# A change to a kernel

A Trainium2 kernel in Tile. Each change is traced through the code before it is run; then its result is given, and at the end why.

## The inputs

From the reference program:

~~~python
D_MODEL = 1024
BATCH = 1
SEQ = 1024
DEPTH = 1
CHUNK = 64
HEAD_DIM = 64
N_HEADS_A = 8
N_HEADS_B = 8
D_A = N_HEADS_A * HEAD_DIM
D_B = N_HEADS_B * HEAD_DIM
D_MIX = D_A + D_B
N_LEFT_CHUNKS = 8
BAND_CHUNKS = N_LEFT_CHUNKS + 1
REL_CLIP = 128
Q_BLOCK = 128
D_FF = 2816
CONV_WIDTH = 3
LN_EPS = 1e-5
DEEPNORM_ALPHA = (2.0 * DEPTH) ** 0.25
DEEPNORM_BETA = (8.0 * DEPTH) ** -0.25
PROJ_COLS = 3 * D_A + N_HEADS_A + 3 * D_B
SPLITS = (D_A, 2 * D_A, 3 * D_A, 3 * D_A + N_HEADS_A,
          3 * D_A + N_HEADS_A + D_B, 3 * D_A + N_HEADS_A + 2 * D_B)
GRID_W = 64
CTX_LEN = 256
N_MIXERS = 3
EPS = 1e-6
D_FF_2 = 4 * D_MODEL
N_DIRS = 2
GLA_HEADS = 4
GLA_DK = D_MODEL // 2
GLA_DV = D_MODEL
GLA_HK = GLA_DK // GLA_HEADS
GLA_HV = GLA_DV // GLA_HEADS
GLA_IN = 2 * GLA_DK + 2 * GLA_DV
GLA_GATE_RANK = 16
GLA_TAU = 16.0
GLA_CHUNK = 64
MLSTM_HEADS = 4
MLSTM_INNER = 2 * D_MODEL
MLSTM_HD = MLSTM_INNER // MLSTM_HEADS
MLSTM_QKV_BLOCK = 4
MLSTM_CONV = 4
MLSTM_CHUNK = 64
def setup_inputs(seed=0):
    out = dict(first_inputs(seed))
    for name, value in second_inputs(seed + 1).items():
        if name != "x":
            out[name + "_2"] = value
    return out
def setup_inputs(seed=0):
    import zlib
    import numpy as np
    out = dict(_drawn_inputs(seed))
    spreads = {}
    factors = {'rel_bias': 5.62,
     'conv_b': 5.966,
     'ctx_2': 3.249,
     'c_ctx_2': 5.108,
     'ada_b_2': 3.26,
     'norm1_g_2': 7.005,
     'norm2_g_2': 19.476,
     'gla_b_a_2': 5.903,
     'gla_g_head_2': 8.0,
     'final_g_2': 7.728}
    for name, (base, spread) in spreads.items():
        noise = np.random.default_rng([zlib.crc32(name.encode()), seed]).standard_normal(out[name].shape)
        drawn = base * np.exp(spread * noise) if base else spread * noise
        out[name] = jnp.asarray(drawn.astype(out[name].dtype))
    for name, factor in factors.items():
        out[name] = (out[name] * factor).astype(out[name].dtype)
    return out
~~~

## The kernel

This version passes the check below. Parts that the changes do not touch are left out, as marked.

~~~python
from collections import deque
from contextlib import ExitStack
import numpy as np
import concourse.bass as bass
import concourse.tile as tile
from concourse import mybir
from concourse.masks import make_identity
F32 = mybir.dt.float32
F32R = mybir.dt.float32r
BF16 = mybir.dt.bfloat16
AF = mybir.ActivationFunctionType
ALU = mybir.AluOpType
PSUM = bass.MemoryType.PSUM
P = 128
D = 1024
T = 1024
NT = T // P
KD = D // P
# ... lines 19 to 22 left out
DFF = 2816
NCH = DFF // P
NMLP = 4096 // P
# ... lines 26 to 28 left out
CTXL = 256
HV = 256
QSC = 128.0 ** -0.5
TAU = 16.0
def drain(gen):
    for _ in gen:
        pass
def merge(gens):
    live = [[g, float(total), 0.0] for g, total in gens]
    while live:
        s = min(live, key=lambda e: e[2] / e[1])
        try:
            s[2] += next(s[0]) or 1.0
        except StopIteration:
            live.remove(s)
def build(tc, I, out, dbg=None, stop=None):
    nc = tc.nc
    PE, ACT, DVE, POOL, SP = nc.tensor, nc.scalar, nc.vector, nc.gpsimd, nc.sync
    ctx = ExitStack()
    def pool(stack, name, bufs, **kw):
        return stack.enter_context(tc.tile_pool(name=name, bufs=bufs, **kw))
    const = pool(ctx, "const", 1)
    actp = pool(ctx, "act", 1)
    rawp = pool(ctx, "wraw", 4)
    wp = pool(ctx, "wsplit", 4)
    banks = {}
    def set_banks(st, n, plan):
        banks.clear()
# ... lines 57 to 72 stand in the diff
            DVE.tensor_tensor(out=l, in0=raw, in1=h, op=ALU.subtract)
        else:
            ACT.activation(h, raw, AF.Identity, scale=scale)
            DVE.scalar_tensor_tensor(out=l, in0=raw, scalar=scale, in1=h, op0=ALU.mult, op1=ALU.subtract)
    def wlist(name):
        a = I[name]
        n = int(np.prod(a.shape[:-2]))
        if len(a.shape) == 4:
            a = a.rearrange("a b p n -> (a b) p n")
        return [a[i] for i in range(n)]
    def w_get(ap, n=P):
        m = ap.shape[-1] // 2
        out = []
        for i in range(2):
            r = rawp.tile([P, m], F32, tag="raw", name="raw")
            SP.dma_start(out=r, in_=ap[:, i * m:i * m + m])
            h = wp.tile([P, m], F32R, tag="wh", name="wh")
            l = wp.tile([P, m], F32R, tag="wl", name="wl")
            split(r, h, l)
            out += [(h[:, c:c + n], l[:, c:c + n]) for c in range(0, m, n)]
        return out
    def mm3(o, ah, al, bh, bl, first, last):
        PE.matmul(out=o, lhsT=ah, rhs=bh, start=first, stop=False)
        PE.matmul(out=o, lhsT=ah, rhs=bl, start=False, stop=False)
        PE.matmul(out=o, lhsT=al, rhs=bh, start=False, stop=last)
# ... lines 98 to 101 left out
    cs = const.tile([P, 16], F32, name="cs")
    convc = const.tile([P, 2 * NCH, 4], F32, name="convc")
    m2d = tc.dram_tile([P, D], F32, name="m2d")
    m5d = tc.dram_tile([P, D], F32, name="m5d")
    def ada(v, c0, n, ar, ac):
        accs = [ac.tile([P, n], F32, tag="acc", name="ada_acc")]
        if v < 2:
            accs.append(ac.tile([P, n], F32, tag="acc2", name="ada_acc2"))
# ... lines 110 to 117 left out
                    x = ac.tile([P, n], F32, tag="prod", name="ada_prod", bufs=2)
# ... lines 119 to 143 left out
    def attention_phase():
        st = ExitStack()
# ... lines 146 to 189 left out
        zt = f1.tile([P, NT * 8], F32, name="zt")
# ... lines 191 to 210 left out
            r = rawp.tile([P, 512], F32, tag="raw", name="raw")
# ... lines 212 to 216 left out
        for k in range(KD):
            r = pp.tile([P, T], F32, tag="P", name="xraw")
# ... lines 219 to 230 left out
            kc = slice(k % 4 * P, k % 4 * P + P)
            for half in range(2):
                c = slice(half * 512, half * 512 + 512)
                mm3(pq[half], qh[:, kc], ql[:, kc], hi[:, k, c], lo[:, k, c], k == 0, k == KD - 1)
                mm3(pk[half], kh[:, kc], kl[:, kc], hi[:, k, c], lo[:, k, c], k == 0, k == KD - 1)
        identb = f1.tile([P, P], BF16, name="identb")
        maskb = f1.tile([P, P], BF16, name="maskb")
        for t, n in ((cs, "cs"), (convc, "conv"), (ng, "norms"), (adab, "ada_b_p"), (ghead, "ghead")):
            SP.dma_start(out=t, in_=I[n])
        make_identity(nc, ident)
        DVE.tensor_copy(out=identb, in_=ident)
        POOL.memset(maskb, 0.0)
        POOL.affine_select(out=maskb, in_=maskb, pattern=[[-1, P]], compare_op=ALU.is_ge, fill=BIG, base=0, channel_multiplier=1)
        POOL.memset(ones, 1.0)
        sel8 = f1.tile([64, 8], F32R, name="sel8")
        selt = f1.tile([64, 8], F32, name="selt")
        DVE.tensor_copy(out=selt, in_=ident[0:64, 0:8])
        DVE.tensor_copy(out=selt[32:64], in_=ident[32:64, 32:40])
        DVE.tensor_copy(out=sel8, in_=selt)
        bf = f1.tile([8, 1], F32, name="bf")
        SP.dma_start(out=bf, in_=I["b_forget"])
# ... lines 252 to 254 left out
        cums = f1.tile([64, T], F32R, name="cums")
        def forget_sums():
            fa = pp.tile([P, T], F32, tag="P", name="fa")[0:8]
            fb = pp.tile([P, T], F32, tag="P", name="fb")[0:8]
            POOL.memset(cums.bitcast(F32), 0.0)
            for half in range(2):
                c = slice(half * 512, half * 512 + 512)
# ... lines 262 to 268 stand in the diff
            ACT.activation(fa, fa, AF.Exp, scale=-1.0)
            ACT.activation(fa, fa, AF.Ln, bias=1.0)
            DVE.tensor_tensor(out=fb, in0=fb, in1=fa, op=ALU.subtract)
            DVE.tensor_tensor_scan(out=fa, data0=ones[0:8].to_broadcast([8, T]), data1=fb, initial=0.0, op0=ALU.mult, op1=ALU.add)
            ACT.copy(cums[0:8], fa)
            DVE.tensor_tensor(out=cums[32:40], in0=fa, in1=cums[0:8], op=ALU.subtract)
        bias = {}
        def make_bias(h):
            bt = bp.tile([P, T], F32, tag="bias", name="bias")
            if h >= 8:
                for half in range(2):
                    c = slice(half * 512, half * 512 + 512)
                    psum = acc("S")
                    PE.matmul(out=psum, lhsT=sel8[:, h - 8:h - 7].to_broadcast([64, P]), rhs=cums[:, c], start=True, stop=True)
                    ACT.copy(bt[:, c], psum)
            else:
                SP.dma_start(out=bt[:, 0:640], in_=I["relb"][h])
                POOL.tensor_scalar(out=bt[:, 0:640], in0=bt[:, 0:640], scalar1=-1.0, scalar2=0.0, op0=ALU.mult, op1=ALU.add)
                POOL.memset(bt[0:64, 576:640], BIG)
                POOL.memset(bt[64:128, 0:64], BIG)
            bias[h] = bt
        Pt = {}
        yacc = {}
        def keys(h, t):
            return 0 if h >= 8 else max(0, t - 4)
        def stage_qk(h, j, i):
# ... lines 295 to 297 left out
            rows = slice(0, 64) if h % 2 == 0 else slice(64, 128)
# ... lines 299 to 301 left out
            Pm = pp.tile([P, T], F32, tag="P", name="P")
# ... lines 303 to 305 left out
            for n, (c0, c1) in enumerate(zip(cuts, cuts[1:])):
                S = acc("S", c1 - c0)
                kc = slice(k0 * P + c0, k0 * P + c1)
                PE.matmul(out=S, lhsT=X[:, tq], rhs=Y[:, kc], start=True, stop=False)
                diag = h >= 8 and c1 == W
                PE.matmul(out=S, lhsT=X[rows, tq], rhs=Dk[rows, kc], start=False, stop=not diag)
                if diag:
                    PE.matmul(out=S[:, c1 - c0 - P:c1 - c0], lhsT=identb, rhs=maskb, start=False, stop=True)
                DVE.tensor_tensor_reduce(out=Pm[:, c0:c1], in0=S, in1=bias[h][:, b0 + c0:b0 + c1], scale=1.0,
                                         scalar=BIG if n == 0 else mx[:, 3:4], op0=ALU.add, op1=ALU.min,
                                         accum_out=mx[:, 0:1] if c1 == W else mx[:, 3:4])
            ACT.activation(Pm[:, 0:W], Pm[:, 0:W], AF.Exp, bias=mx[:, 0:1], scale=-1.0, accum_out=mx[:, 1:2])
            DVE.reciprocal(out=mx[:, 2:3], in_=mx[:, 1:2])
            POOL.tensor_scalar(out=Pm[:, 0:W], in0=Pm[:, 0:W], scalar1=mx[:, 2:3], scalar2=0.0, op0=ALU.mult, op1=ALU.add)
            Pt[h, t] = Pm
        def items(h, j):
# ... lines 322 to 327 left out
            for kb, qs in [(kb, (0, 1)) for kb in full] + [(kb, (i,)) for kb, i in part]:
                n = P * len(qs)
                if used + n > 512:
                    grans.append((cur, used))
                    cur, used = [], 0
                cur.append((kb, qs, used))
                used += n
            grans.append((cur, used))
            return grans
        def stage_t(h, j, gran):
            cur, used = gran
            tp = acc("ptp")
            for kb, qs, off in cur:
# ... lines 341 to 347 stand in the diff
            DVE.tensor_tensor(out=pl[:, 0:used], in0=tp[:, 0:used], in1=ph[:, 0:used], op=ALU.subtract)
# ... lines 349 to 355 stand in the diff
                lhsT = V[kb][:, h % 4].rearrange("p a d -> p (a d)")
                w = P * len(qs)
                o = yps[:, qs[0] * P:qs[0] * P + w]
                for m, part in enumerate(pt):
                    PE.matmul(out=o, lhsT=lhsT, rhs=part[:, off:off + w], start=(first and n == 0 and m == 0),
                              stop=(last and n == len(cur) - 1 and m == 1))
        def stage_y(h, j):
            yps = yacc.pop((h, j))
            p, r, c = h // 2, (h % 2) * 64, slice(j * 256, j * 256 + 256)
            rows = slice(r, r + 64)
            tmp = sm.tile([64, 256], F32, tag="ytmp", name="ytmp", bufs=2)
            ACT.copy(tmp, yps[64:128])
            y = sm.tile([P, 256], F32, tag="ysum", name="ysum", bufs=2)
            DVE.tensor_tensor(out=y[rows], in0=yps[0:64], in1=tmp, op=ALU.add)
            if p < 7 or stop == "attn":
                SP.dma_start(out=ydram[p][rows, c], in_=y[rows])
            else:
                kk = (p + 4) % 8
                split(y[rows], hi[rows, kk, c], lo[rows, kk, c])
        vdone = [0]
        feed = [iter(())]
        def need_v(n):
            while vdone[0] < n:
                next(feed[0])
        pend = deque()
        pvdone = [0]
        def pv_next():
            cur, g, pt, first, last = pend.popleft()
            need_v(8 * (cur[0] // 4) + 2 * cur[1] + 2)
            stage_pv(*cur, g, pt, first, last)
            if last:
# ... lines 387 to 400 left out
        def attn():
            for n, cur in enumerate(units):
                yield from ahead(2 * n + AHEAD + 1)
                grans = items(*cur)
                for gi, g in enumerate(grans):
                    pt = stage_t(*cur, g)
                    pend.append((cur, g, pt, gi == 0, gi == len(grans) - 1))
                    if gi == 0:
                        yield from ahead(2 * n + AHEAD + 2)
# ... lines 410 to 424 left out
        def projections(p):
            if p % 2 == 0:
                while pvdone[0] < 8 * p:
                    yield 300
                for c in v_proj(p // 2):
                    vdone[0] += 1
                    yield c
                if p == 0:
                    forget_sums()
# ... lines 434 to 440 stand in the diff
        mod = modulation()
        def some(gen, n):
            for _ in range(n):
                try:
                    yield next(gen)
                except StopIteration:
                    return
        def split_y(p):
            kk = (p + 4) % 8
# ... lines 450 to 456 stand in the diff
                    while pvdone[0] < 8 * i + 8:
                        yield 1
                    split_y(i)
                    yield 1
        for p in range(8):
            feed[0] = projections(p)
            merge([(some(mod, 13), 13), (until_pair(), attn_cost(p)), (feed[0], 20801 * ((p % 2 == 0) + (p < 7)) + 1), (split_ys(p), 6)])
        return st
    st = attention_phase()
    if stop == "attn":
        for p in range(8):
            for c in (slice(0, 512), slice(512, T)):
                r = rawp.tile([P, 512], F32, tag="raw", name="raw")
                SP.dma_start(out=r, in_=ydram[p][:, c])
                SP.dma_start(out=dbg["y"][(p + 4) % 8][:, c], in_=r)
# ... lines 472 to 475 left out
    resp = pool(ctx, "res", 1)
    res = [resp.tile([P, D], F32, name=f"res{t}") for t in range(NT)]
    small = pool(ctx, "small", 4)
    x2d = [tc.dram_tile([P, D], F32, name=f"x2d{t}") for t in range(NT)]
    hd = [tc.dram_tile([P, D], F32, name=f"hd{t}") for t in range(NT)]
    s0d = tc.dram_tile([8, P, HV], F32, name="s0d")
    def toks(t):
        return slice(t * P, t * P + P)
    def rstd_of(v, eps, scale=1.0):
        t = small.tile([P, 2], F32, tag="rstd", name="rstd")
        DVE.tensor_scalar(out=t[:, 0:1], in0=v, scalar1=scale, scalar2=eps, op0=ALU.mult, op1=ALU.add)
        POOL.tensor_tensor(out=t[:, 1:2], in0=t[:, 0:1], in1=mhalf, op=ALU.pow)
# ... lines 488 to 500 stand in the diff
        ss = small.tile([P, 1], F32, tag="ss", name="ss")
        ACT.activation(junk, r, AF.Square, accum_out=ss)
        return rstd_of(ss, eps, 1.0 / n)
    def transposed(src, t, hi_t=None, lo_t=None, full=None, scale=None, shift=None, use="xtp"):
        hi_t = hi if hi_t is None else hi_t
        lo_t = lo if lo_t is None else lo_t
        for b in range(2):
# ... lines 508 to 514 stand in the diff
                    k = 4 * b + j
                    ACT.activation(full[:, k, :], tp[:, j * P:j * P + P], AF.Identity, bias=shift[:, k:k + 1], scale=scale[:, k:k + 1])
                o = full[:, 4 * b:4 * b + 4, :]
            h = hi_t[:, 4 * b:4 * b + 4, toks(t)]
            if full is None:
                ACT.copy(h, o)
            else:
                POOL.tensor_scalar(out=h, in0=o, scalar1=1.0, scalar2=0.0, op0=ALU.mult, op1=ALU.add)
            DVE.tensor_tensor(out=lo_t[:, 4 * b:4 * b + 4, toks(t)], in0=o, in1=h, op=ALU.subtract)
    def bcast(dst, name, row=0):
        a = I[name]
        SP.dma_start(out=dst, in_=a[row:row + 1, :].to_broadcast([P, D]))
    def square_product(wname, wo, done, scale=None, ks=range(KD)):
        W = I[wname]
        for half in range(2):
            ws = []
            for k in ks:
                r = wo.tile([P, 512], F32, tag="raw", name="woraw", bufs=2)
                SP.dma_start(out=r, in_=W[k, half])
                h = wo.tile([P, 512], F32R, tag="h", name="woh")
                l = wo.tile([P, 512], F32R, tag="l", name="wol")
                split(r, h, l, None if scale is None else scale[:, k:k + 1])
                ws.append((h, l))
            for t in range(NT):
                psum = acc("sq")
                for i, k in enumerate(ks):
                    mm3(psum, hi[:, k, toks(t)], lo[:, k, toks(t)], *ws[i], i == 0, i == KD - 1)
# ... lines 542 to 547 left out
    def gate_weights():
# ... lines 549 to 551 left out
        SP.dma_start(out=ba, in_=I["b_a"])
        for d in range(2):
            r = rawp.tile([96, 512], F32, tag="raw", name="a2raw")
            for i in range(3):
                SP.dma_start(out=r[32 * i:32 * i + 32], in_=I["a2"][:, d, :])
            ACT.copy(a2s[:, d, :], r)
            DVE.tensor_tensor(out=a2s[32:64, d, :], in0=r[32:64], in1=a2s[32:64, d, :], op=ALU.subtract)
    def low_rank(hs, ht, c0, n):
# ... lines 560 to 566 stand in the diff
    def gates(hs, h, c0, n, e, with_q):
        m = n // P
        ts = slice(c0 // P, c0 // P + m)
        t12, eq, ek = [], [], []
        for d in range(2):
            b = ba[:, 4 * d + h:4 * d + h + 1]
            z = acc("z", n)
            PE.matmul(out=z, lhsT=a2s[:, d, h * P:h * P + P], rhs=hs[:, c0:c0 + n], start=True, stop=True)
# ... lines 575 to 578 left out
            DVE.tensor_scalar(out=t2, in0=z, scalar1=b, scalar2=0.0, op0=ALU.add, op1=ALU.min)
            t12.append((t1, t2))
        for t1, t2 in t12:
            ACT.activation(t1, t1, AF.Ln, bias=1.0)
        for d, (t1, t2) in enumerate(t12):
            DVE.tensor_tensor(out=t2, in0=t2, in1=t1, op=ALU.subtract)
            for t in range(m):
                DVE.tensor_tensor_scan(out=t1[:, toks(t)], data0=ones.to_broadcast([P, P]), data1=t2[:, toks(t)], initial=0.0, op0=ALU.mult, op1=ALU.add)
            t3 = t1.rearrange("p (t s) -> p t s", s=P)
            DVE.tensor_copy(out=e[d][:, 2, ts], in_=t3[:, :, 63])
            DVE.tensor_tensor(out=e[d][:, 3, ts], in0=t3[:, :, 127], in1=e[d][:, 2, ts], op=ALU.subtract)
            ACT.activation(e[d][:, 0:2, ts], e[d][:, 2:4, ts], AF.Exp, scale=1.0 / TAU)
            DVE.tensor_tensor(out=t3, in0=t3, in1=e[d][:, 2, ts].unsqueeze(2).to_broadcast([P, m, P]), op=ALU.subtract)
            if d == 1:
                DVE.tensor_tensor(out=t1, in0=t2, in1=t1, op=ALU.subtract)
            if with_q:
                q = ge.tile([P, n], F32, tag="q", name="eq")
                ACT.activation(q, t1, AF.Exp, scale=1.0 / TAU)
                eq.append(q)
            k = ge.tile([P, n], F32, tag="k", name="ek")
            ACT.activation(k, t1, AF.Exp, scale=-1.0 / TAU)
            ek.append(k)
        return eq, ek
    def tile_factors(e, nt):
        for d in range(2):
            if d == 0:
                DVE.tensor_tensor(out=e[d][:, 2, 0:nt - 1], in0=e[d][:, 0, 1:nt], in1=e[d][:, 1, 0:nt - 1], op=ALU.mult)
            else:
                DVE.tensor_tensor(out=e[d][:, 2, 1:nt], in0=e[d][:, 0, 1:nt], in1=e[d][:, 1, 0:nt - 1], op=ALU.mult)
    def decays():
        return [gs.tile([P, 4, NT], F32, tag=f"e{d}", name="e") for d in range(2)]
    def feature_product(w, ah, al, N):
        w = w_get(w)
        for c0 in range(0, N, 512):
            c = slice(c0, min(N, c0 + 512))
            psum = acc("fp", c.stop - c0)
            for k in range(KD):
                mm3(psum, *w[k], ah[:, k, c], al[:, k, c], k == 0, k == KD - 1)
            yield c0 // 512, psum
    def token_product(w2, ah, al, nt, n=HV):
        w = [a for half in w2 for a in w_get(half, n)]
        for t in range(nt):
            psum = acc("tokp", n)
            for k in range(KD):
                mm3(psum, ah[:, k, toks(t)], al[:, k, toks(t)], *w[k], k == 0, k == KD - 1)
            yield t, psum
    def k_tokens(kts, bufs=None):
# ... lines 626 to 632 stand in the diff
    def context(st):
        nonlocal gc, gt, ge, gv, gs
        gc = pool(st, "cc", 1)
        gt, ge, gv, gs = (pool(st, n, b) for n, b in (("gtc", 2), ("gec", 4), ("gvc", 4), ("gsc", 2)))
        gate_weights()
        ch = gc.tile([P, KD, CTXL], F32R, name="ctx_h")
        cl = gc.tile([P, KD, CTXL], F32R, name="ctx_l")
        hs = gc.tile([96, CTXL], F32R, name="ctx_hs")
        for t in range(2):
            x, f = res[6], res[7]
            SP.dma_start(out=x, in_=I["ctx"][toks(t), :])
            rs = rms_of(x, f)
            ACT.activation(x, x, AF.Identity, scale=rs)
            transposed(x, t, ch, cl, f.rearrange("p (k t) -> p k t", k=KD), vec["gsc"], vec["shc"], use="ctp")
            yield 900
        ht = [gc.tile([P, 32], F32, name=f"ctx_ht{t}") for t in range(2)]
        def decay(h):
            e = decays()
            _, ek = gates(hs, h, 0, CTXL, e, False)
            tile_factors(e, 2)
            return e, ek
        def states(h, ek, v, e):
            kts = []
            for d in range(2):
# ... lines 657 to 659 left out
                DVE.tensor_scalar(out=ek[d], in0=ek[d], scalar1=fin, scalar2=None, op0=ALU.mult)
                DVE.tensor_scalar(out=ek[d][:, toks(a)], in0=ek[d][:, toks(a)], scalar1=step, scalar2=None, op0=ALU.mult)
                kts += [ek[d][:, toks(t)] for t in range(2)]
            k = k_tokens(kts, 1)
            yield 500
            psum = acc("dS", 2 * HV)
            for d in range(2):
                for t in range(2):
                    PE.matmul(out=psum[:, d * HV:d * HV + HV], lhsT=k[:, toks(2 * d + t)], rhs=v[t], start=(t == 0), stop=(t == 1))
            for d in range(2):
                s = gt.tile([P, HV], F32, tag="t1", name="S0")
                ACT.copy(s, psum[:, d * HV:d * HV + HV])
                SP.dma_start(out=s0d[2 * h + d], in_=s)
            yield 1700
        for h in range(4):
            v = []
            def values():
                for t, psum in token_product(Wgv[2 * h:2 * h + 2] if h else Wgv0, ch, cl, 2, HV if h else HV + 32):
                    v.append(gv.tile([P, HV], F32, tag="v", name="vctx"))
                    ACT.copy(v[t], psum[:, 0:HV])
                    if h == 0:
                        ACT.copy(ht[t], psum[:, HV:HV + 32])
                    yield 2600
            if h == 0:
                yield from values()
                low_rank(hs, ht, 0, CTXL)
                ahead = decay(0)
            else:
                yield from values()
            e, ek = ahead
            if h < 3:
                ahead = decay(h + 1)
            yield 300
            for _, psum in feature_product(Wg[2 * h + 1], ch, cl, CTXL):
                for d in range(2):
                    DVE.tensor_tensor(out=ek[d], in0=psum, in1=ek[d], op=ALU.mult)
                yield 2600
# ... lines 697 to 703 stand in the diff
        bcast(g, "ln1_g")
        bcast(b, "ln1_b")
        junk = aux.tile([P, D], BF16, name="junk")
        mv = {}
        def done(t, half, psum):
            c = slice(half * 512, half * 512 + 512)
            if half == 0:
                mv[t] = aux.tile([P, 6], F32, name=f"mv{t}")
                SP.dma_start(out=res[t], in_=I["x"][toks(t), :])
# ... lines 713 to 719 stand in the diff
    mixed()
    def dump_res(key):
        for t in range(NT):
            SP.dma_start(out=dbg[key][toks(t), :], in_=res[t])
        ctx.close()
    if stop == "x1":
        return dump_res("x1")
    def up(w, name):
        w = w_get(w)
        psum = acc("up", T)
        for half in range(2):
            c = slice(half * 512, half * 512 + 512)
# ... lines 732 to 737 stand in the diff
            SP.dma_start(out=r, in_=wds[2 * ch + half])
            if by_col is not None:
                POOL.tensor_tensor(out=r, in0=r, in1=by_col[:, half * 512:half * 512 + 512], op=ALU.mult)
            h = wdp.tile([P, 512], F32R, tag="h", name="wdh")
            l = wdp.tile([P, 512], F32R, tag="l", name="wdl")
            split(r, h, l)
            return h, l
        def one(t, half, ws):
            psum = acc("down")
            for n, ch in enumerate(chs):
                gh, gl = g[ch]
                mm3(psum, gh[:, toks(t)], gl[:, toks(t)], *ws[n], n == 0, n == len(chs) - 1)
            evac(t, half, psum)
        if tile_outer:
            ws = [[load(ch, half) for ch in chs] for half in range(2)]
            for t in range(NT):
                for half in range(2):
                    one(t, half, ws[half])
                yield t
        else:
            for half in range(2):
                ws = [load(ch, half) for ch in chs]
                for t in range(NT):
                    one(t, half, ws)
# ... lines 762 to 768 stand in the diff
        gp = pool(st, "gp", 4)
        wdr = pool(st, "wdr", 2)
        cp = pool(st, "cp", 2)
        Wu, Wd = wlist("w_up"), wlist("w_down")
        groups = [list(range(i, min(i + 3, NCH))) for i in range(1, NCH, 3)]
        groups = [[0]] + groups
        def conv(psum, i, tag):
            o = cp.tile([P, T], F32, tag=tag, name="conv")
# ... lines 777 to 783 stand in the diff
                r = res[t][:, half * 512:half * 512 + 512]
                if n == 0:
                    DVE.scalar_tensor_tensor(out=r, in0=r, scalar=ALPHA, in1=psum, op0=ALU.mult, op1=ALU.add)
                elif n < len(groups) - 1:
                    DVE.tensor_tensor(out=r, in0=r, in1=psum, op=ALU.add)
                else:
                    if half == 0:
                        mv[t] = sums()
                    add_sum(r, psum, r, mv[t][:, half:half + 1])
                    if half == 1:
                        norm2(t)
# ... lines 795 to 800 stand in the diff
                gb.extend(gp.tile([P, D], F32, tag=c, name=f"ln2{c}") for c in ("gh", "gl"))
                bcast(gb[0], "ln2_g")
                bcast(gb[1], "ln2_b")
                junk.append(wdr.tile([P, D], BF16, tag="r", name="junk"))
            layer_norm(res[t], mv[t], *gb, junk[0])
            if stop != "x2":
                SP.dma_start(out=x2d[t], in_=res[t])
        def norm1(t):
            xn = cp.tile([P, D], F32, tag="cg", name="xn")
            rs = rms_of(res[t], junk[0])
            POOL.tensor_scalar(out=xn, in0=res[t], scalar1=rs, scalar2=0.0, op0=ALU.mult, op1=ALU.add)
            full = cp.tile([P, KD, P], F32, tag="cv", name="full")
            transposed(xn, t, full=full, scale=vec["gs1"], shift=vec["sh1"])
        def first_values():
            for t, psum in token_product(Wgv0, hi, lo, NT, HV + 32):
                ACT.copy(v0[t], psum[:, 0:HV])
                DVE.tensor_copy(out=ht[t], in_=psum[:, HV:HV + 32])
                yield
        def modulation():
            for v in range(2, 6):
                for c in range(0, D, 256):
# ... lines 822 to 832 stand in the diff
            o = gp.tile([P, T], F32R, tag="gh", name="gh"), gp.tile([P, T], F32R, tag="gl", name="gl")
            split(cv, *o)
            return o
        prev = iter(())
        for n, chs in enumerate(groups):
            last = n == len(groups) - 1
            g = {ch: halved(gated(ch)) for ch in (chs[:1] if last else chs)}
            if last:
                wait = {ch: gated(ch) for ch in chs[1:]}
                drain(prev)
                g.update({ch: halved(cv) for ch, cv in wait.items()})
            prev = down(chs, g, Wd, wdr, wdp, evac(n), last)
            if not last:
                next(prev)
                if n < len(groups) - 2:
# ... lines 848 to 857 left out
    ht = [r[:, 512:544] for r in res]
    v0 = [r[:, D - HV:D] for r in res]
# ... lines 860 to 862 left out
    gla_st = ExitStack()
    set_banks(gla_st, "g", {"z": (1, 2, "z hps"), "att": (1, 1, "att"), "kt": (1, 1, "ktp"), "mm": (1, 2, "fp tokp"), "dS": (1, 1, "dS"), "o": (1, 1, "o")})
# ... lines 865 to 869 left out
    POOL.affine_select(out=mask2[:, 0, :], in_=mask2[:, 0, :], pattern=[[1, P]], compare_op=ALU.is_ge, fill=0.0, base=0, channel_multiplier=-1)
    POOL.affine_select(out=mask2[:, 1, :], in_=mask2[:, 1, :], pattern=[[-1, P]], compare_op=ALU.is_ge, fill=0.0, base=0, channel_multiplier=1)
    hs = gc.tile([96, T], F32R, name="hs")
    head = {}
    def prepare(h):
        G = [([], [], e) for e in decays()]
        for c0 in range(0, T, 512):
# ... lines 877 to 882 left out
        for i, psum in feature_product(Wg[2 * h], hi, lo, T):
# ... lines 884 to 886 left out
        for i, psum in feature_product(Wg[2 * h + 1], hi, lo, T):
# ... lines 888 to 891 left out
        for t, psum in token_product(Wgv[2 * h:2 * h + 2], hi, lo, NT) if h else ():
            v.append(gv.tile([P, HV], F32, tag="v", name="v"))
# ... lines 894 to 897 left out
    def scan(h):
# ... lines 899 to 907 left out
        kt = {}
# ... lines 909 to 924 left out
        for t in range(NT):
# ... lines 926 to 942 left out
            DVE.tensor_scalar(out=dst, in0=o, scalar1=rs, scalar2=None, op0=ALU.mult)
    def gate_out(h):
        for t, psum in token_product(Wgr[2 * h:2 * h + 2], hi, lo, NT):
            s = gs.tile([P, HV], F32, tag="sil", name="sil")
            ACT.activation(s, psum, AF.Silu)
            dst = res[t][:, h * HV:h * HV + HV]
            DVE.tensor_tensor(out=dst, in0=dst, in1=s, op=ALU.mult)
# ... lines 950 to 957 left out
    def o_projection():
        st = ExitStack()
        set_banks(st, "o", {"sq": (1, 4, "sq"), "tp": (1, 4, "xtp")})
        for t in range(NT):
            transposed(res[t], t)
        wo = pool(st, "wo", 8)
        aux = pool(st, "aux", 1)
        aux2 = pool(st, "aux2", 2)
        m = aux.tile([P, D], F32, name="m2b")
        SP.dma_start(out=m, in_=m2d)
        def done(t, half, psum):
            c = slice(half * 512, half * 512 + 512)
            r = res[t]
            x = aux2.tile([P, 512], F32, tag="x", name="x2res")
            SP.dma_start(out=x, in_=x2d[t][:, c])
            DVE.tensor_tensor(out=r[:, c], in0=psum, in1=m[:, c], op=ALU.mult)
# ... lines 974 to 980 stand in the diff
                transposed(xn, t, full=full, scale=vec["gs2"], shift=vec["sh2"])
        drain(square_product("w_o", wo, done, scale=ghead))
        st.close()
    o_projection()
    if stop == "h":
# ... lines 986 to 1004 stand in the diff
                r = res[t][:, c]
                if n == 0:
# ... lines 1007 to 1020 stand in the diff
                        rs = rstd_of(ss[t][:, 2:3], EPS, 1.0 / D)
                        for c in (slice(0, 512), slice(512, D)):
                            r = res[t][:, c]
                            DVE.scalar_tensor_tensor(out=r, in0=r, scalar=rs, in1=fg[:, c], op0=ALU.mult, op1=ALU.mult)
# ... lines 1025 to 1035 stand in the diff
            drain(down(chs, g, W2, wdr, wdp, evac(n), n == last, m5 if n == last else None))
        st.close()
    mlp()
    ctx.close()
def tiles_of(w, cols):
    a = w[:, cols]
    n = a.shape[1]
    return np.ascontiguousarray(a.reshape(KD, P, n).transpose(1, 0, 2).reshape(P, KD * n))
def halves(w, cols):
    a = w[:, cols]
    n = a.shape[1]
    return np.ascontiguousarray(a.reshape(2, 4, P, n).transpose(0, 2, 1, 3).reshape(2, P, 4 * n))
def by_part(v):
    return np.ascontiguousarray(v.reshape(8, P).T)
def cut(w):
    return np.ascontiguousarray(w.reshape(-1, P, 2, 512).transpose(0, 2, 1, 3))
def layout(inp):
# ... lines 1053 to 1056 left out
    o["xT"] = np.ascontiguousarray(x.T).reshape(KD, P, T)
# ... lines 1058 to 1115 left out
~~~

## The check

Each version is built for the chip and then run in the instruction-level simulator with its race detector on. The run must end, and the outputs must be finite and agree with the reference within bounds. A version can fail by a data race, a semaphore race, a deadlock, NaN or inf, wrong values, a read of memory that it has not written, or a refusal by the build. The simulator fills memory that was never written with NaN and refuses most reads of bytes that still belong to an earlier tile. Tile gives a tile its slot at its first write; tiles of one tag take their slots in the order in which the code first writes them, while other ready work may be reordered; a deadlock over slots is found when the kernel is built. The race detector takes semaphore waits and drains, with what follows from them, as order. Queue order serves between TensorE's matmuls and transposes, except in the row-tile case below; on another engine it does not order a compute instruction's write after an earlier compute instruction's read, whatever the distance. It also counts as data races, when nothing orders them, two engines on one PSUM bank and 32-partition quadrant, reads included; two matmuls from different row tiles of one tiling mode into one bank and quadrant; and two Pool instructions in which different Q7 cores both read or both write the same 16 partitions, the cores being counted from each operand's start partition. A wait on an engine's compute instruction covers its earlier compute instructions. Most reads of SBUF or PSUM bytes last written under another tensor's name are refused, padding included.

## Change 1, to the kernel above

~~~diff
--- before.py
+++ after.py
@@ -57,16 +57,22 @@
         for tag, (width, bufs, uses) in plan.items():
             pl = pool(st, f"ps{n}{tag}", bufs, space=PSUM)
             for u in uses.split():
-                banks[u] = (pl, tag, 512 * width)
+                banks.setdefault(u, deque()).append((pl, tag, 512 * width))
     def acc(use, n=512):
-        pl, tag, width = banks[use]
+        pl, tag, width = banks[use][0]
+        banks[use].rotate(-1)
         return pl.tile([P, width], F32, tag=tag, name=use)[:, 0:n]
+    def exp_tables(after):
+        with tc.issue_after(after.ins):
+            ACT.preload_act_table_set("natural_log_exp_and_others")
     ident = const.tile([P, P], F32, name="ident")
     ones = const.tile([P, 1], F32, name="ones")
     mhalf = const.tile([P, 1], F32, name="mhalf")
     POOL.memset(mhalf, -0.5)
     hi = actp.tile([P, KD, T], F32R, name="act_hi")
     lo = actp.tile([P, KD, T], F32R, name="act_lo")
+    def transpose(o, a):
+        PE.transpose(out=o, in_=a, identity=ident)
     def split(raw, h, l, scale=None):
         if scale is None:
             ACT.copy(h, raw)
@@ -262,7 +268,7 @@
                 zps = acc("S")
                 for t in range(4):
                     tt = 4 * half + t
-                    PE.transpose(out=zps[0:8, t * P:t * P + P], in_=zt[:, tt * 8:tt * 8 + 8], identity=ident)
+                    transpose(zps[0:8, t * P:t * P + P], zt[:, tt * 8:tt * 8 + 8])
                 z8 = zps[0:8, :]
                 ACT.activation(fa[:, c], z8, AF.Abs, bias=bf)
                 DVE.tensor_scalar(out=fb[:, c], in0=z8, scalar1=bf, scalar2=0.0, op0=ALU.add, op1=ALU.min)
@@ -341,7 +347,7 @@
                 for n, i in enumerate(qs):
                     t = 2 * j + i
                     kk = (kb - keys(h, t)) * P
-                    PE.transpose(out=tp[:, off + n * P:off + n * P + P], in_=Pt[h, t][:, kk:kk + P], identity=ident)
+                    transpose(tp[:, off + n * P:off + n * P + P], Pt[h, t][:, kk:kk + P])
             ph = ptp.tile([P, 512], F32R, tag="ph", name="ph")
             pl = ptp.tile([P, 512], F32R, tag="pl", name="pl")
             ACT.copy(ph[:, 0:used], tp[:, 0:used])
@@ -349,7 +355,7 @@
             return ph, pl
         def stage_pv(h, j, gran, pt, first, last):
             if first:
-                yacc[h, j] = acc("y", 256)
+                yacc[h, j] = acc("proj" if h >= 14 and j % 2 else "y", 256)
             yps = yacc[h, j]
             cur, used = gran
             for n, (kb, qs, off) in enumerate(cur):
@@ -434,7 +440,7 @@
             if p < 7:
                 yield from qk_proj(p + 1)
         def modulation():
-            ACT.activation(cs, cs, AF.Silu)
+            exp_tables(ACT.activation(cs, cs, AF.Silu))
             for v in range(2):
                 for c in range(0, D, 256):
                     yield from ada(v, c, 256, ar, f1)
@@ -450,7 +456,8 @@
             for c in (slice(0, 512), slice(512, T)):
                 y = rawp.tile([P, 512], F32, tag="raw", name="yl")
                 SP.dma_start(out=y, in_=ydram[p][:, c])
-                split(y, hi[:, kk, c], lo[:, kk, c])
+                ACT.copy(hi[:, kk, c], y)
+                POOL.tensor_tensor(out=lo[:, kk, c], in0=y, in1=hi[:, kk, c], op=ALU.subtract)
         def split_ys(p):
             if p == 7 and stop != "attn":
                 for i in range(7):
@@ -488,13 +495,13 @@
         return t[:, 1:2]
     def sums():
         return small.tile([P, 6], F32, tag="mv", name="mv")
-    def layer_norm(r, mv, g, b, junk):
+    def layer_norm(r, mv, g, b, junk, eng=None):
         DVE.tensor_scalar(out=mv[:, 2:3], in0=mv[:, 0:1], scalar1=mv[:, 1:2], scalar2=-1.0 / D, op0=ALU.add, op1=ALU.mult)
         ACT.activation(junk, r, AF.Square, bias=mv[:, 2:3], accum_out=mv[:, 3:4])
         rs = rstd_of(mv[:, 3:4], LN_EPS, 1.0 / D)
         POOL.tensor_scalar(out=r, in0=r, scalar1=mv[:, 2:3], scalar2=rs, op0=ALU.add, op1=ALU.mult)
         DVE.tensor_tensor(out=r, in0=r, in1=g, op=ALU.mult)
-        DVE.tensor_tensor(out=r, in0=r, in1=b, op=ALU.add)
+        (eng or DVE).tensor_tensor(out=r, in0=r, in1=b, op=ALU.add)
     def add_sum(o, a, b, s):
         DVE.tensor_tensor_reduce(out=o, in0=a, in1=b, scale=1.0, scalar=0.0, op0=ALU.add, op1=ALU.add, accum_out=s)
     def rms_of(r, junk, eps=EPS, n=D):
@@ -508,7 +515,8 @@
             tp = acc(use)
             for j in range(4):
                 k = 4 * b + j
-                PE.transpose(out=tp[:, j * P:j * P + P], in_=src[:, k * P:k * P + P], identity=ident)
+                with tc.high_priority():
+                    transpose(tp[:, j * P:j * P + P], src[:, k * P:k * P + P])
             o = tp.rearrange("p (k t) -> p k t", k=4)
             if full is not None:
                 for j in range(4):
@@ -560,7 +568,7 @@
         c = slice(c0, c0 + n)
         psum = acc("hps", n)[0:32]
         for t in range(n // P):
-            PE.transpose(out=psum[:, toks(t)], in_=ht[c0 // P + t], identity=ident)
+            transpose(psum[:, toks(t)], ht[c0 // P + t])
         ACT.copy(hs[0:32, c], psum)
         ACT.copy(hs[32:64, c], psum)
         DVE.tensor_tensor(out=hs[64:96, c], in0=psum, in1=hs[0:32, c], op=ALU.subtract)
@@ -626,7 +634,7 @@
         n = len(kts) * P
         tp = acc("ktp", n)
         for i, kt in enumerate(kts):
-            PE.transpose(out=tp[:, toks(i)], in_=kt, identity=ident)
+            transpose(tp[:, toks(i)], kt)
         k = gs.tile([P, n], F32, tag="ktok", name="ktok", bufs=bufs)
         ACT.copy(k, tp)
         return k
@@ -697,7 +705,7 @@
             yield from states(h, ek, v, e)
     def mixed():
         st = ExitStack()
-        set_banks(st, "m", {"tp": (1, 2, "xtp"), "sq": (1, 3, "sq"), "c": (1, 2, "z hps fp tokp"), "ct": (1, 1, "ctp ktp dS")})
+        set_banks(st, "m", {"c": (1, 2, "z hps fp tokp"), "ct": (1, 1, "ctp ktp dS"), "tp": (1, 2, "xtp"), "sq": (1, 3, "sq")})
         wo = pool(st, "wo", 8)
         aux = pool(st, "aux", 1)
         g, b = aux.tile([P, D], F32, name="ln1g"), aux.tile([P, D], F32, name="ln1b")
@@ -713,7 +721,7 @@
                 POOL.tensor_scalar(out=res[t], in0=res[t], scalar1=ALPHA, scalar2=0.0, op0=ALU.mult, op1=ALU.add)
             add_sum(res[t][:, c], psum, res[t][:, c], mv[t][:, half:half + 1])
             if half == 1:
-                layer_norm(res[t], mv[t], g, b, junk)
+                layer_norm(res[t], mv[t], g, b, junk, POOL if t < 6 else DVE)
                 transposed(res[t], t)
         merge([(square_product("w_out", wo, done, ks=(4, 5, 6, 7, 0, 1, 2, 3)), 83200), (context(st), CTXSHARE)])
         st.close()
@@ -732,6 +740,78 @@
             for k in range(KD):
                 mm3(psum[:, c], *w[k], hi[:, k, c], lo[:, k, c], k == 0, k == KD - 1)
         return psum
+    H1, H2 = slice(0, 512), slice(512, T)
+    def token_sums(tx, tmp):
+        for j in range(2):
+            b = {}
+            for n, (k, c) in enumerate(((j, H1), (j, H2), (j + 2, H1), (j + 2, H2))):
+                b[n] = tmp()
+                (DVE if n % 2 else POOL).tensor_tensor(out=b[n], in0=hi[:, k, c], in1=lo[:, k, c], op=ALU.add)
+            b11, b12, b21, b22 = (b[n] for n in range(4))
+            t3 = tmp()
+            POOL.tensor_tensor(out=t3, in0=b22, in1=b12, op=ALU.subtract)
+            DVE.tensor_tensor(out=b12, in0=b12, in1=b11, op=ALU.subtract)
+            DVE.tensor_tensor(out=b22, in0=b22, in1=b12, op=ALU.subtract)
+            POOL.tensor_tensor(out=b21, in0=b21, in1=b22, op=ALU.subtract)
+            split(b12, hi[:, j, H2], lo[:, j, H2])
+            for n, t in enumerate((b22, t3, b21)):
+                split(t, tx[0][:, n, j, :], tx[1][:, n, j, :])
+    def up_pair(wa, wb, tx, tmp, c1, c2):
+        def raw(n=512):
+            return rawp.tile([P, n], F32, tag="raw", name="raw")
+        def parts(r, n=512):
+            h, l = (wp.tile([P, n], F32R, tag=t, name=t) for t in ("wh", "wl"))
+            split(r, h, l)
+            return lambda i: (h[:, i * P:i * P + P], l[:, i * P:i * P + P])
+        ra, rb, pa, pb, s12, s4 = raw(), raw(), raw(), raw(), raw(), raw(256)
+        SP.dma_start(out=ra, in_=wa[:, 0:512])
+        SP.dma_start(out=rb, in_=wb[:, 0:512])
+        SP.dma_start(out=pa, in_=wa[:, 512:D])
+        a11, a12, a21, a22 = ra[:, 0:256], ra[:, 256:512], rb[:, 0:256], rb[:, 256:512]
+        POOL.tensor_tensor(out=s12[:, 0:256], in0=a21, in1=a22, op=ALU.add)
+        POOL.tensor_tensor(out=s12[:, 256:512], in0=s12[:, 0:256], in1=a11, op=ALU.subtract)
+        A = parts(ra)
+        S12 = parts(s12)
+        PA = parts(pa)
+        POOL.tensor_tensor(out=a21, in0=a11, in1=a21, op=ALU.subtract)
+        S3A22 = parts(rb)
+        POOL.tensor_tensor(out=s4, in0=a12, in1=s12[:, 256:512], op=ALU.subtract)
+        S4 = parts(s4, 256)
+        SP.dma_start(out=pb, in_=wb[:, 512:D])
+        PB = parts(pb)
+        th, tl = tx
+        def prod(o, w, i0, x, start, stop=False):
+            for j in range(2):
+                mm3(o, *w(i0 + j), *x(j), start and j == 0, stop and j == 1)
+        def plain(o, w, c, start, stop):
+            for i in range(4):
+                mm3(o, *w(i), hi[:, 4 + i, c], lo[:, 4 + i, c], start and i == 0, stop and i == 3)
+        def act(k, c):
+            return lambda j: (hi[:, k + j, c], lo[:, k + j, c])
+        def sums(n):
+            return lambda j: (th[:, n, j, :], tl[:, n, j, :])
+        p1, s5 = tmp(), tmp()
+        def group(*steps):
+            o = acc("up")
+            for n, (f, *args) in enumerate(steps):
+                f(o, *args, n == 0, n == len(steps) - 1)
+            return o
+        def add(o, a, b, eng=DVE):
+            eng.tensor_tensor(out=o, in0=a, in1=b, op=ALU.add)
+        ACT.copy(p1, group((prod, A, 0, act(0, H1))))
+        add(c1[:, H1], group((prod, A, 2, act(2, H1)), (plain, PA, H1)), p1)
+        add(c2[:, H1], group((plain, PB, H1), (prod, S3A22, 2, sums(2))), p1)
+        add(c2[:, H2], group((plain, PB, H2)), p1)
+        add(c1[:, H2], group((plain, PA, H2), (prod, S4, 0, act(2, H2))), p1)
+        ACT.copy(s5, group((prod, S12, 0, act(0, H2))))
+        add(c1[:, H2], c1[:, H2], s5, POOL)
+        add(c2[:, H2], c2[:, H2], s5, POOL)
+        s6 = tmp()
+        ACT.copy(s6, group((prod, S12, 2, sums(0))))
+        add(c1[:, H2], c1[:, H2], s6, POOL)
+        add(s6, group((prod, S3A22, 0, sums(1))), s6)
+        add(c2[:, H1], c2[:, H1], s6, POOL)
+        add(c2[:, H2], c2[:, H2], s6, POOL)
     def down(chs, g, wds, wdr, wdp, evac, tile_outer, by_col=None):
         def load(ch, half):
             r = wdr.tile([P, 512], F32, tag="r", name="wdraw")
@@ -762,7 +842,7 @@
                 yield half
     def ffn():
         st = ExitStack()
-        set_banks(st, "f", {"mm": (1, 2, "down"), "tp": (1, 2, "xtp ada"), "big": (2, 2, "up tokp")})
+        set_banks(st, "f", {"mm": (1, 2, "down"), "tp": (1, 2, "xtp ada"), "big2": (2, 1, "up tokp"), "big": (2, 1, "up tokp")})
         wdp = pool(st, "wdp", 6)
         ar = pool(st, "ar", 2)
         ac = pool(st, "ac", 1)
@@ -777,7 +857,7 @@
             c = convc[:, i, :]
             ACT.activation(o, psum, AF.Identity, scale=c[:, 2:3], bias=c[:, 3:4])
             DVE.scalar_tensor_tensor(out=o[:, 1:T], in0=psum[:, 0:T - 1], scalar=c[:, 1:2], in1=o[:, 1:T], op0=ALU.mult, op1=ALU.add)
-            DVE.scalar_tensor_tensor(out=o[:, 2:T], in0=psum[:, 0:T - 2], scalar=c[:, 0:1], in1=o[:, 2:T], op0=ALU.mult, op1=ALU.add)
+            seen.append(DVE.scalar_tensor_tensor(out=o[:, 2:T], in0=psum[:, 0:T - 2], scalar=c[:, 0:1], in1=o[:, 2:T], op0=ALU.mult, op1=ALU.add))
             return o
         def evac(n):
             def f(t, half, psum):
@@ -795,6 +875,7 @@
             return f
         gb = []
         mv = {}
+        seen = []
         junk = []
         def norm2(t):
             if not gb:
@@ -822,11 +903,14 @@
                     yield from ada(v, c, 256, ar, ac)
         mod = modulation()
         def gated(ch):
-            for _ in range(7):
-                next(mod, None)
             cv = conv(up(Wu[2 * ch], "uv"), 2 * ch, "cv")
             cg = conv(up(Wu[2 * ch + 1], "ug"), 2 * ch + 1, "cg")
-            ACT.activation(cg, cg, AF.Gelu_apprx_tanh)
+            with tc.issue_after(seen[-1].ins):
+                for _ in range(7):
+                    next(mod, None)
+            gelu = ACT.activation(cg, cg, AF.Gelu_apprx_tanh)
+            if ch == NCH - 1:
+                exp_tables(gelu)
             DVE.tensor_tensor(out=cv, in0=cv, in1=cg, op=ALU.mult)
             return cv
         def halved(cv):
@@ -974,7 +1058,7 @@
             DVE.tensor_tensor(out=r[:, c], in0=r[:, c], in1=x, op=ALU.add)
             if half == 1:
                 SP.dma_start(out=hd[t], in_=r)
-                xn = aux2.tile([P, D], F32, tag="xn", name="xn2")
+                xn = aux2.tile([P, D], F32, tag="xn", name="xn2", bufs=3)
                 full = aux2.tile([P, KD, P], F32, tag="full", name="full2")
                 rs = rms_of(r, xn)
                 POOL.tensor_scalar(out=xn, in0=r, scalar1=rs, scalar2=0.0, op0=ALU.mult, op1=ALU.add)
@@ -986,19 +1070,19 @@
         return dump_res("h")
     def mlp():
         st = ExitStack()
-        set_banks(st, "p", {"big": (2, 2, "up"), "mm": (1, 4, "down")})
-        gp = pool(st, "gp2", 4)
+        set_banks(st, "p", {"big": (1, 5, "up"), "mm": (1, 3, "down")})
+        gp = pool(st, "gp2", 2)
         wdr = pool(st, "wdr2", 2)
-        wdp = pool(st, "wdp2", 6)
-        rp = pool(st, "rp2", 2)
+        wdp = pool(st, "wdp2", 4)
+        rp = pool(st, "rp2", 3)
+        tp = pool(st, "tp2", 3)
         fc = pool(st, "fc2", 1)
         W1, W2 = wlist("mlp_w1"), wlist("mlp_w2")
-        groups = [[0, 1]] + [list(range(i, i + 3)) for i in range(2, NMLP, 3)]
+        groups = [[i, i + 1] for i in range(0, NMLP, 2)]
         last = len(groups) - 1
-        m5 = fc.tile([P, D], F32, name="m5b")
-        SP.dma_start(out=m5, in_=m5d)
-        fg = fc.tile([P, D], F32, name="fg")
-        bcast(fg, "final_g")
+        tx = [fc.tile([P, 3, 2, 512], F32R, name=n) for n in ("txh", "txl")]
+        def tmp():
+            return tp.tile([P, 512], F32, tag="t", name="tmp")
         def evac(n):
             def f(t, half, psum):
                 c = slice(half * 512, half * 512 + 512)
@@ -1007,14 +1091,14 @@
                     return ACT.copy(r, psum)
                 DVE.tensor_tensor(out=r, in0=r, in1=psum, op=ALU.add)
                 if n == last - 1:
-                    h = rp.tile([P, 512], F32, tag="h", name="hres")
+                    h = wdr.tile([P, 512], F32, tag="r", name="hres")
                     SP.dma_start(out=h, in_=hd[t][:, c])
                     DVE.tensor_tensor(out=r, in0=r, in1=m5[:, c], op=ALU.mult)
                     POOL.tensor_tensor(out=r, in0=r, in1=h, op=ALU.add)
                 elif n == last:
                     if half == 0:
                         ss[t] = small.tile([P, 3], F32, tag="ss2", name="ss2")
-                    sq = rp.tile([P, 512], F32, tag="h", name="sq")
+                    sq = wdr.tile([P, 512], F32, tag="r", name="sq")
                     ACT.activation(sq, r, AF.Square, accum_out=ss[t][:, half:half + 1])
                     if half == 1:
                         DVE.tensor_tensor(out=ss[t][:, 2:3], in0=ss[t][:, 0:1], in1=ss[t][:, 1:2], op=ALU.add)
@@ -1025,11 +1109,27 @@
                             SP.dma_start(out=out[toks(t), c], in_=r)
             return f
         ss = {}
+        m5 = fc.tile([P, D], F32, name="m5b")
+        SP.dma_start(out=m5, in_=m5d)
+        fg = None
+        early = []
+        def whole():
+            if not early:
+                r = gp.tile([P, T], F32, tag=("gh", "gl")[len(order) % 2], name="sums")
+                order.append(0)
+                early.extend((r[:, H1], r[:, H2]))
+            return early.pop(0)
+        order = []
+        token_sums(tx, whole)
         for n, chs in enumerate(groups):
             g = {}
-            for ch in chs:
-                r = rp.tile([P, T], F32, tag="r", name="relu")
-                ACT.activation(r, up(W1[ch], "u"), AF.Relu)
+            cs = [rp.tile([P, T], F32, tag="r", name="u") for _ in chs]
+            up_pair(*(W1[ch] for ch in chs), tx, tmp, *cs)
+            if n == last:
+                fg = rp.tile([P, D], F32, tag="r", name="fg")
+                bcast(fg, "final_g")
+            for ch, r in zip(chs, cs):
+                ACT.activation(r, r, AF.Relu)
                 ACT.activation(r, r, AF.Square)
                 g[ch] = gp.tile([P, T], F32R, tag="gh", name="gh"), gp.tile([P, T], F32R, tag="gl", name="gl")
                 split(r, *g[ch])
~~~

### Trace

1. Hunks in order.
- `set_banks`/`acc`: a use holds a deque of pools, rotated per call. New `exp_tables`, `transpose` wrapper.
- Five transposes go through the wrapper; the one in `transposed` gets `high_priority`.
- `stage_pv`: `yacc` comes from PSUM use "proj" for h ≥ 14 and odd j.
- `modulation`, `gated`: table preload after Silu and after the last Gelu; ada steps move under `issue_after(seen[-1].ins)`.
- `split_y`: `lo` is written by POOL.
- `layer_norm`: last add on POOL for t < 6.
- Bank plans "m" (reordered), "f" (two pools of 1 for "up tokp"), "p" (5 + 3 banks).
- New `token_sums`, `up_pair`: tags raw, wh, wl, t, gh, gl, r; tiles txh, txl.
- `xn2` gets bufs 3; mlp pools resized; `hres`, `sq` move to wdr tag r; `fg` moves to rp tag r.

2. Banks. Plan f: 2+2+2+2 = 8. Plan p: 5+3 = 8. Plan m: 2+1+2+3 = 8. In f, "up" alternates big2, big; `gated` calls `up` twice, and each `conv` frees its tile. "tokp" rotates its own deque over the same pools; each psum is read by ACT and DVE as before, within one tile. The attention plan is left out, so the size of "proj" is unseen. Units are per head h with j in 0..3; 8 pairs p give h 0..15. h ≥ 14 is p = 7, where `projections` runs neither `v_proj` (odd p) nor `qk_proj` (p < 7 false), so "proj" has no other user then.

3. POOL operands. `layer_norm`: r, b are SBUF. `split_y`: y, `hi`, `lo` are SBUF; POOL writing an F32R tile occurs already in `transposed`, and the Trainium skill does not forbid it. In `up_pair`, `add(..., POOL)` takes c1, c2, s5, s6, all SBUF; every `group` result goes to ACT or DVE, one PSUM input each. All span 128 partitions from 0, so each Q7 core keeps its own 16.

4. Algebra of `up_pair`. A weight row is k-major, 128 columns per k: a11 = wa k0,1; a12 = wa k2,3; a21, a22 likewise of wb. b11 = (k j, H1), b12 = (k j, H2), b21 = (k j+2, H1), b22 = (k j+2, H2).
- T3 = b22−b12; T1 = b12−b11 into `hi[:, j, H2]`; T2 = b22−T1; T4' = b21−T2. tx order: T2, T3, T4'.
- S1 = a21+a22, S2 = S1−a11, S3 = a11−a21, S4 = a12−S2. P1 = a11·b11, P5 = S1·T1, P6 = S2·T2, P7 = S3·T3.
- c1 H1 = P1 + a12·b21 + plain. Right.
- c1 H2 = P1 + S4·b22 + P5 + P6; `hi[:, 2+j, H2]` is unmodified b22. Standard Winograd C12.
- c2 H2 = P1+P5+P6+P7 = C22.
- c2 H1 = P1+P6+P7 + a22·(b21−T2) = U3 − a22(T2−b21) = C21.
`plain` reads k 4..7, untouched. `start` is set only on a group's first matmul. The overwrite of `a21` follows `s12`'s read and precedes `parts(rb)`. Values agree up to fp32 rounding.

5. `whole` and tags gh, gl, 2 slots each. j = 0: five `tmp()` calls take gh#1 (b11, b12), gl#1 (b21, b22), gh#2 H1 (t3). j = 1: b11 = gh#2 H2, gl#2 = (b12, b21), gh#3 = (b22, t3). gh#3 needs gh#1 freed; its last reader is `split(b12)` of j = 0, independent of j = 1. Each half is written before it is read. Group 0 then takes two gh and two gl after the sums finish. Free.

6. Tag raw, 4 slots, six tiles per pair. First writes in code order: ra, rb, pa, s12, s4, pb. s4 needs a freed slot and reads ra and s12, so it must come from pa or rb. pa frees after `parts(pa)`; rb after `parts(rb)`. These need wh/wl slots.

7. Tags wh, wl, 4 slots each. Order: A, S12, PA, S3A22, S4, PB. The first four take all slots, so pa and rb free, s4 and pb get raw slots. S4 needs a weight slot: A is last read in group 2 (A, PA), which needs only A, PA, so S4 takes it. PB needs another slot, from S12, PA, S3A22 or S4.
- Group 3 opens with PB; group 4 uses PB; PA is last read in group 5; S4 in group 5; S12 in groups 6, 7; S3A22 in groups 3 and 8.
- Question: can group 5 run before group 3? Each group calls `acc("up")`, tag "big" of one pool, first written by the group's opening matmul. Tiles of one tag are first written in code order. Group 3's first write is `plain(PB, H1)`, which needs PB. Groups 5 to 8 cannot be first written before groups 3 and 4.
- So PA, S4, S12, S3A22 all stay live until after group 3 starts, and group 3 needs PB: five live tiles against the slots of `wp`.

8. Count of slots checked against the code: `wp = pool(ctx, "wsplit", 4)`, and `parts` passes no `bufs`. Is the slot size an escape? Slots are sized to the largest tile; S4 at 256 columns takes a whole one. Recount after group 2: held are S12, PA, S3A22, S4, four of four. PB waits. Could PB precede S4? The code writes S4 first: `S4 = parts(s4, 256)` stands above `PB = parts(pb)`, same tags. Could S12 free early? Its readers are groups 6 and 7, both "big" tiles after group 3. The deque for "up" in plan p has one entry, so every group shares one tag. The five PSUM slots do not alter the order of first writes. The cycle: PB's first write waits on a release, every release waits on group 5 or later, these wait on group 3's first write, which waits on PB. It arises at n = 0, the first pair.

9. Remaining places. Tag t, 3 slots: p1, s5, s6 fit. Tag r of rp, 3 slots: two `cs`, with `fg` third at n = last = 15, written after the earlier pair frees; its first read is in `evac(last)`. `wdp2` 4 slots: with `tile_outer`, 2 halves × 2 channels = 4. `wdr` tag r, 2 slots: loads free after `split`, before `hres` or `sq`. `issue_after` adds edges only on DVE, to the last `conv` instruction, which needs no ada result in printed lines; the ada body is left out.

10. SBUF in mlp, KiB per partition: hi, lo 64; raw 8; wp 16; res 32; gp 16; wdr 4; wdp 16; rp 12; tp 6; tx 2 × 12 = 24; m5 4. Sum 202. Before: 120 + gp 32 + wdr 4 + wdp 24 + rp 12 + fc 8 = 200. Printed constants add about 1.3 KiB (ident 512 B, convc 704 B, small ones); the rest is left out, so the total cannot be formed. The printed 203.3 lies under the roughly 208 usable that the Trainium skill's "SBUF — State Buffer" gives.

11. Weighing. Arithmetic, operands and banks close. The space sum is near the limit but not shown over it. The slot cycle of steps 7 and 8 on tags wh and wl holds on every schedule under the first-write rule, and is expected to be found at build. The forecast is a deadlock.

Verdict before the run: it deadlocks (chance of passing: 17 in 100).

### Result

The version deadlocked.

~~~text
DeadlockException: Deadlock detected!
Tile wh_18819 (needed by I-18821, InstTensorCopy from kernel.py::78) is waiting for a slot of tag 'wh' (without tag= or offset=, a tile's tag is its name) of pool 'wsplit' (bufs=4); all of that tag's slots are held by wh_18800, wh_18804, wh_18809, wh_18814.
Tile wdh_19269 (needed by I-19271, InstTensorCopy from kernel.py::78) is waiting for a slot of tag 'h' of pool 'wdp2' (bufs=4); all of that tag's slots are held by wdh_18951, wdh_18957, wdh_19027, wdh_19033.
Tile wdraw_19343 (needed by I-19344, InstDMACopy from kernel.py::818) is waiting for a slot of tag 'r' of pool 'wdr2' (bufs=2); all of that tag's slots are held by wdraw_19267, wdraw_19273.
Tile raw_19107 (needed by I-19112, InstTensorTensor from kernel.py::771) is waiting for a slot of tag 'raw' (without tag= or offset=, a tile's tag is its name) of pool 'wraw' (bufs=4); all of that tag's slots are held by raw_18788, raw_19103, raw_19104, raw_19105.
If the tiles on a line above must be live at the same time, raise bufs= for their tag or give some of them another tag.
  line 1212, in kernel: with _tile.TileContext(nc, schedule_with_timeline_sim=True) as tc:
~~~

## Trying a fix

Step 8 found this. `wh_18819` is PB's tile; holders `wh_18800`, `wh_18804`, `wh_18809`, `wh_18814` are S12, PA, S3A22, S4. The PA and S4 group must precede both PB groups; reordering needs no extra space. Lines for `wdh`, `wdraw` and `raw` follow from it.

~~~diff
--- before.py
+++ after.py
@@ -801,7 +801,7 @@
         ACT.copy(p1, group((prod, A, 0, act(0, H1))))
         add(c1[:, H1], group((prod, A, 2, act(2, H1)), (plain, PA, H1)), p1)
+        add(c1[:, H2], group((plain, PA, H2), (prod, S4, 0, act(2, H2))), p1)
         add(c2[:, H1], group((plain, PB, H1), (prod, S3A22, 2, sums(2))), p1)
         add(c2[:, H2], group((plain, PB, H2)), p1)
-        add(c1[:, H2], group((plain, PA, H2), (prod, S4, 0, act(2, H2))), p1)
         ACT.copy(s5, group((prod, S12, 0, act(0, H2))))
         add(c1[:, H2], c1[:, H2], s5, POOL)
~~~

Group 2 frees A for S4; the third group then reads PA and S4 and frees both, so PB gets a slot before its first group. At most four tiles of `wh` or `wl` are live. Sums, operands, buffer counts and space stay the same, and `c1` is still first written before `c2`. What remains is a fault the build stopped before showing: a race, the rounding of the new products, or a left-out line. Chance of passing: 82 in 100.

The patched version passed the check.

The run confirms that the build finds a slot for PB with the three lines reordered, and that the outputs agree; the patched version was not run on a chip. The patch cures the fault for the check and keeps every product and sum. It gives up nothing that the failing version had, since there PB never got a slot. "must precede" is too strong: with the same four slots, writing PB's tiles before S4's would also break the cycle, because PB would take A's slot and S4 would take PB's after the fourth group. A fifth slot for both tags would break it too, but it adds 4.5 KiB, which passes the roughly 208 KiB by the corrected figures below.

## Why change 1 failed

The deciding rule comes from the check, not from a skill page: tiles of one tag are first written in code order. It binds the PSUM tag "big" as well as `wh` and `wl`, so a later `group` cannot start early to free a weight slot. Before the change `up` took two weight tiles per tag from `w_get` and read both within one PSUM tile, so four slots sufficed.

On a chip. The build stops while the instructions are being ordered, so no program exists and nothing reaches a chip.

The trace in hindsight. Two remarks off the path to the verdict are false, in steps 9 and 10. Step 9 says that `issue_after` adds edges only on DVE, but `exp_tables` also uses it behind an ACT instruction, for a table preload on ACT. The figures listed in step 10 add up to 202 and 200 KiB, but raw 8 and wp 16 are too low. Slots take the size of the tag's largest tile, and `token_product` with `HV + 32` needs eight weights of 288 columns from four tiles, so `w_get` makes tiles of 576 columns. That gives 9 and 18 KiB, sums of 205 and 203, and 206.3 in place of 203.3, still under 208.

Steps 7 and 8 decided the case, and they hold. Step 2 rested on the left-out attention plan for "proj", step 9 on the left-out ada body, and step 10 on an incomplete total. Step 3 closed POOL's F32R write on existing use in the kernel. The patched version leaves those lines and all pool sizes alone, so its pass settles all four doubts, for the build and the simulator only. The trace named no second fault, and the run showed none.

To carry over. When a change writes more tiles of one tag than the tag has `bufs`, list them in first-write order with each one's accesses, and check that each tile beyond the count gets the slot of a tile none of whose reads and writes waits, directly or through other tiles, on the new tile. Count the first-write order of the consumers' PSUM tag as a dependency.
